# A change to a kernel

A Trainium2 kernel in raw Bass. Each change is traced through the code before it is run; then its result is given, and at the end why.

## The inputs

From the reference program:

~~~python
D_MODEL = 1024
BATCH = 1
SEQ = 256
DEPTH = 2
MIX_WIDTH = D_MODEL
HALF_W = MIX_WIDTH // 2
HEAD_DIM = 64
A_HEADS = HALF_W // (2 * HEAD_DIM)
A_QK_W = A_HEADS * 2 * HEAD_DIM
A_V_W = A_HEADS * 2 * HEAD_DIM
B_HEADS = HALF_W // HEAD_DIM
B_W = B_HEADS * HEAD_DIM
IDX_HEADS = 8
IDX_DIM = 32
DSA_TOPK = 256
C_HEADS = HALF_W // HEAD_DIM
C_W = C_HEADS * HEAD_DIM
MOBA_BLOCK = 256
MOBA_TOPK = 3
S5_GROUP_CH = 16
S5_GROUPS = HALF_W // S5_GROUP_CH
S5_STATE = 64
S5_W = S5_GROUPS * S5_GROUP_CH
ROPE_THETA = 500000.0
ROT_HEAD = HEAD_DIM // 4
ROT_IDX = IDX_DIM // 4
Q_BLOCK = 128
MOBA_QBLOCK = 64
N_GROUPS = 4
EXPERTS_PER_GROUP = 8
N_EXPERTS = N_GROUPS * EXPERTS_PER_GROUP
TOPK_FINE = 2
EXPERT_FF = 512
MOE_BLOCK = 128
NORM_EPS = 1e-6
N_EVEN = (DEPTH + 1) // 2
N_ODD = DEPTH // 2
EVEN_SPLIT = (A_QK_W, A_QK_W, A_V_W, B_W, B_W, B_W, IDX_HEADS * IDX_DIM, IDX_DIM, IDX_HEADS)
EVEN_IN = sum(EVEN_SPLIT)
ODD_SPLIT = (C_W, C_W, C_W, S5_W)
ODD_IN = sum(ODD_SPLIT)
~~~

The reference program's inputs, by name, type and shape:

~~~text
x: float32 [1, 256, 1024]
c: float32 [1, 1024]
ada_w: float32 [2, 1024, 6144]
ada_b: float32 [2, 6144]
moe_wg: float32 [2, 1024, 4]
moe_bg: float32 [2, 4]
moe_we: float32 [2, 1024, 32]
moe_be: float32 [2, 32]
moe_w1: float32 [2, 32, 1024, 512]
moe_w3: float32 [2, 32, 1024, 512]
moe_w2: float32 [2, 32, 512, 1024]
ev_w_in: float32 [1, 1024, 3368]
ev_w_out: float32 [1, 1024, 1024]
a_qn: float32 [1, 64]
a_kn: float32 [1, 64]
a_lq1: float32 [1, 64]
a_lk1: float32 [1, 64]
a_lq2: float32 [1, 64]
a_lk2: float32 [1, 64]
a_subln: float32 [1, 128]
b_qn: float32 [1, 64]
b_kn: float32 [1, 64]
b_idx_kn: float32 [1, 32]
od_w_in: float32 [1, 1024, 2048]
od_w_out: float32 [1, 1024, 1024]
c_qn: float32 [1, 64]
c_kn: float32 [1, 64]
s5_lam_re: float32 [1, 32, 64]
s5_lam_im: float32 [1, 32, 64]
s5_b_re: float32 [1, 32, 64, 16]
s5_b_im: float32 [1, 32, 64, 16]
s5_c_re: float32 [1, 32, 16, 64]
s5_c_im: float32 [1, 32, 16, 64]
s5_d: float32 [1, 32, 16]
s5_log_dt: float32 [1, 32]
s5_glu_w: float32 [1, 512, 512]
s5_glu_b: float32 [1, 512]
~~~

## The kernel

This version passes the check below. Parts that the changes do not touch are left out, as marked.

~~~python
from contextlib import ExitStack
import concourse.bass as bass
from concourse import mybir
F32 = mybir.dt.float32
I32 = mybir.dt.int32
ALU = mybir.AluOpType
ACT = mybir.ActivationFunctionType
AX = mybir.AxisListType.X
P = 128
D = 1024
KD = D // P
TOK = 256
TT = TOK // P
LAYERS = 2
NE, NG, EPG = 32, 4, 8
# ... lines 16 to 20 left out
HD = 64
# ... lines 22 to 31 left out
RING = 6
SLOT = 4096
IN0_ORDER = [6, 3, 4, 0, 1, 5, 2]
IN1_ORDER = [3, 0, 1, 2]
# ... lines 36 to 42 stand in the diff
N_MIX1 = N_MOE[0] + 3 * 32
N_ALL = N_MOE[1] + 3 * 32
def n_of(l, *what):
    return LOADS0.index(what) if l == 0 else N_MIX1 + LOADS1.index(what)
def stream():
    slot, fill, old, last, count = [], [], [], {}, [0] * RING
    for n in range(N_ALL):
        s = n % RING
        count[s] += 1
        slot.append(s)
        fill.append(count[s])
        old.append(last.get(s))
        last[s] = n
    return slot, fill, old
SLOT_OF, FILL_OF, OLD_OF = stream()
# ... lines 58 to 64 stand in the diff
    order = [(0, 0), (0, 1)]
    for e in range(1, NE):
        order += [(e, 0), (e, 1), (e - 1, 2)]
# ... lines 68 to 71 left out
    at, n = {}, 0
# ... lines 73 to 75 left out
        at[name] = (n, n + w)
# ... lines 77 to 79 left out
def build(nc, a, cst_d, out_d):
    ctx = ExitStack()
    with ctx:
        def sb(name, shape, dt=F32):
            return ctx.enter_context(nc.sbuf_tensor(name, shape, dt))
        def sem(name):
            return ctx.enter_context(nc.semaphore(name))
        ring = sb("ring", [P, RING, SLOT])
        cst = sb("cst", [P, CONST_W])
        xT = sb("xT", [P, KD, TOK])
        hT = sb("hT", [P, KD, TOK])
        htok = sb("htok", [P, TT, D])
        modrow = sb("modrow", [P, 512])
        brow = sb("brow", [48 * LAYERS, P])
        modb = sb("modb", [P, LAYERS, 48])
        modc = sb("modc", [P, LAYERS, 48])
        crep = sb("crep", [P, KD, 32])
# ... lines 97 to 117 stand in the diff
        wt = sb("wt", [P, TT, PADE])
        cnti = sb("cnti", [P, LAYERS], I32)
        WORK = 14336
        work = sb("work", [P, WORK])
        def C(name):
            lo, hi = CONST_AT[name]
            return cst[:, lo:hi]
        ident, ones, tri = C("ident"), C("ones"), C("tri")
# ... lines 126 to 139 left out
                return ap
        prow = work[0:1, 0:PROWS]
        c = Carve(TT * EV_IN)
# ... lines 143 to 153 stand in the diff
        at0 = c.at
        sqs = c(16, HD)
        c.at = at0
# ... lines 157 to 160 left out
        relu_sb = [htok[:, u_, :].rearrange("p (a b) -> p a b", a=4) for u_ in range(2)]
        c.at = TT * EV_IN + 16 * TOK
        PT = c(2, 4, P)
        c = Carve()
        z1 = c(TT, OD_QKV)
        uT = c(4, TOK)
        tmp16_1 = c(2, 16, 16)
# ... lines 168 to 180 stand in the diff
        Sd = c(4, GE * CH)
        Sw = c(4, GE * CH)
        SwT = c(2, 2, TOK)
# ... lines 184 to 188 left out
        ph = c(2, 2, TOK)
# ... lines 190 to 214 left out
        A4 = ctx.enter_context(nc.psum_tensor("A4", [P, 4, 512], F32))
        B4, B5, B6, B7 = (ctx.enter_context(nc.psum_tensor(f"B{i}", [P, 512], F32)) for i in (4, 5, 6, 7))
        TRB = [B6, B7]
        OB = [B4, B5]
        slot_full = [sem(f"slot_full{i}") for i in range(RING)]
        slot_used = sem("slot_used")
        in_cst, in_x, in_c, in_par, in_late = sem("in_cst"), sem("in_x"), sem("in_c"), sem("in_par"), sem("in_late")
        in_brow, par_rows, par_ready = sem("in_brow"), sem("param_rows"), sem("params_ready")
        s_dve, s_act, s_pool = sem("dve_chain"), sem("act_chain"), sem("pool_chain")
        x_tr = sem("x_transposed")
        x_ev = sem("output_rows")
        c_exp, c_silu, c_tr, c_ready = sem("c_exp"), sem("c_silu"), sem("c_transposed"), sem("c_ready")
        ada_done = sem("ada_rows_done")
        sq_ready, ssq_done, var_ready, sd_ready, h_ready = (sem(n) for n in ("sq_ready", "ssq_done", "var_ready", "sd_ready", "h_ready"))
        proj_done, z_ready = sem("proj_done"), sem("z_ready")
        ms_ready, sq_root = sem("ms_ready"), sem("sq_root")
        tr_done, tr_ev = sem("tr_done"), sem("tr_evacuated")
        qk_ready = sem("qk_ready")
        idx_s, idx_relu, idx_acc_s = sem("idx_logits"), sem("idx_relu"), sem("idx_accumulated")
        score, score_read, negmax, expd, attn_ready = (sem(n) for n in ("score", "score_read", "negmax", "exp_done", "attn_ready"))
        pv_done, o_ready = sem("pv_done"), sem("o_ready")
        wout_done, x_upd = sem("wout_done"), sem("x_updated")
        lam_s, lam_e = sem("lam_sums"), sem("lam_exps")
        logit_done, route_d, route_e, mask_ready, rank_done = (sem(n) for n in (
            "logit_done", "route_diff", "route_exp", "mask_ready", "rank_done"))
        class MoeSems:
            def __init__(self, tag):
                def own(name):
                    return sem(name + tag)
# ... lines 244 to 257 left out
        more = [MoeSems(f"_more{l}") for l in range(LAYERS)]
        more_full = [[sem(f"more_full{l}_{m}") for m in range(3)] for l in range(LAYERS)]
        ranks_down = [sem(f"ranks_lowered{l}") for l in range(LAYERS)]
        cnt_ready = sem("chunks_counted")
        more_over = sem("more_steps_over")
        out_s = sem("out_written")
        p5_tr, p5_dt, p5_arg, p5_sc, p5_bt, p5_lam = (sem(n) for n in ("s5_lam_T", "s5_dt", "s5_arg", "s5_sincos", "s5_bt_in", "s5_turns"))
# ... lines 265 to 270 stand in the diff
        def slot(n):
            return SLOT_OF[n]
        def fills(n):
            return 16 * FILL_OF[n]
        def used_after(n):
            if n < N_MIX1:
                return n + 1
            return N_MOE[0] + sum(what[0] != "tab" for what in LOADS1[:n - N_MIX1 + 1])
# ... lines 279 to 282 left out
        def slot_rows(n):
            return ring[:, slot(n), :].rearrange("p (k n) -> p k n", k=2)
        def slot4(n):
            return ring[:, slot(n), :].rearrange("p (k n) -> p k n", k=4)
        L0_UNITS = [(1, b, t) for t in range(TT) for b in range(4)] + [(0, b, t) for t in range(TT) for b in range(4)]
        L1_UNITS = [(2, b, t) for t in range(TT) for b in range(4)]
        N0, N1 = len(L0_UNITS), len(L1_UNITS)
        LAG_PT, LAG_PV = 3, 4
        ADA1_COLS_AT = 1
# ... lines 292 to 298 stand in the diff
            if j == ADA1_COLS_AT:
                ORDER.append("ada1c0")
        ORDER += ["oB0", "oB1", "oA0", "oA1", "h0_0", "h0_1", "h0_2", "h0_3", "ada1r1", "ada1c1", "ada1r2", "ada1c2",
                  "C0", "C1", "C2", "C3"]
        ORDER += [f"p{N0 + j}" for j in range(N1)] + ["oC0", "oC1", "h1_0", "h1_1", "h1_2", "h1_3"]
        U = {name: u for u, name in enumerate(ORDER)}
# ... lines 305 to 307 left out
        def more_chunks(eng, l, body, before=None, after=None):
# ... lines 309 to 320 left out
        def _(sp):
            def slot_free(n):
# ... lines 323 to 325 left out
                for l in range(LAYERS):
                    if 0 <= old - N_MOE[l] < 3 * NE:
                        e, m = MOE_ORDER[old - N_MOE[l]]
# ... lines 329 to 335 stand in the diff
                slot_free(n)
                sp.dma_start(dst, src).then_inc(slot_full[slot(n)], 16)
            def load_mixer(l):
                w_in, w_out = (a["ev_w_in"], a["ev_w_out"]) if l == 0 else (a["od_w_in"], a["od_w_out"])
                for q, what in enumerate(LOADS0 if l == 0 else LOADS1):
                    n = q + (0, N_MIX1)[l]
                    if what[0] == "ada":
                        r, q4 = divmod(what[2], 4)
                        load(n, slot_rows(n), a["ada_w"][what[1], 256 * q4:256 * q4 + 256, 2048 * r:2048 * r + 2048]
                             .rearrange("(k p) n -> p k n", p=P))
                    elif what[0] == "in":
                        ch = (IN0_ORDER, IN1_ORDER)[l][what[1]]
                        w = min(512, EV_IN - 512 * ch) if l == 0 else 512
# ... lines 349 to 356 stand in the diff
                        load(n, slot4(n), w_out[0, 512 * what[1]:512 * what[1] + 512, :].rearrange("(k p) n -> p k n", p=P))
            def load_moe(l):
# ... lines 359 to 361 left out
                for e, m in MOE_ORDER:
                    n = n_moe(l, e, m)
                    load(n, ring[:, slot(n), :], (w1, w3, w2)[m][NE * l + e])
                def more_loads(gb, i):
                    for j in range(GE):
                        for m, w in enumerate((w1, w3, w2)):
                            sp.wait_ge(more[l].y, gb * GE + (j + 1))
                            src = w[bass.ds(i * GE + (NE * l + j), 1)].rearrange("e p n -> p (e n)")
                            sp.dma_start(ring[:, slot(m), :], src).then_inc(more_full[l][m], 16)
                def ring_empty(c):
                    sp.wait_ge(main.y, NE * (l + 1) + 1)
                def ring_free(c):
                    sp.wait_ge(more[l].y, c * NE + (NE + 1))
                    sp.sem_inc(more_over, 1)
                more_chunks(sp, l, more_loads, before=ring_empty, after=ring_free)
            sp.dma_start(cst[:, :], cst_d).then_inc(in_cst, 16)
            sp.dma_start(htok[:, :, :], a["x"][0].rearrange("(t p) d -> p t d", p=P)).then_inc(in_x, 16)
# ... lines 379 to 382 left out
        def _(pe):
            def full(n):
                pe.wait_ge(slot_full[slot(n)], fills(n))
            units = [0]
            def pass_bank(name):
                u = units[0]
                assert ORDER[u] == name, (ORDER[u], name)
                units[0] += 1
                if u >= 2:
                    pe.wait_ge(tr_ev, u - 1)
                return TRB[u % 2]
            def tr_unit(name, parts, waits=()):
                for s, v in waits:
                    pe.wait_ge(s, v)
                bank = pass_bank(name)
# ... lines 398 to 400 left out
                ins.then_inc(tr_done, 1)
# ... lines 402 to 414 left out
            def ada_rows(l, r):
                bank = pass_bank(f"ada{l}r{r}")
                ada_part(bank, l, r, range(KD))
                pe.nop().then_inc(tr_done, 1)
# ... lines 419 to 434 left out
            def project0(ch, n, done):
                full(n)
                w = min(512, EV_IN - 512 * ch)
                for t in range(TT):
                    if done + t >= 2:
                        pe.wait_ge(z_ready, done + t - 1)
                    bank = OB[t]
# ... lines 442 to 477 left out
            def att_pv(base, j, s, b, t):
                pe.wait_ge(tr_ev, U[f"p{base + j}"] + 1)
# ... lines 480 to 502 left out
            def out_proj(l, cc):
# ... lines 504 to 507 left out
                for b in range(4):
                    for k in range(4):
                        for f in (2 * b, 2 * b + 1):
                            ins = pe.matmul(A4[:, b, TOK * (f % 2):TOK * (f % 2) + TOK],
                                            slot4(n)[:, k, P * f:P * f + P], hT[:, 4 * cc + k, :],
                                            start=(cc == 1 and k == 0 and f % 2 == 0), stop=(cc == 0 and k == 3),
                                            skip_group_check=True)
# ... lines 515 to 524 left out
            def moe(l):
# ... lines 526 to 597 left out
                pe.wait_ge(tr_ev, U[f"h{l}_3"] + 1)
# ... lines 599 to 644 left out
            pe.transpose(B4[:, 0:KD], ctmp[:, :], ident[0:KD, 0:KD]).then_inc(c_tr, 1)
            for t in range(TT):
                for h in range(2):
                    tr_unit(f"x{2 * t + h}", [htok[:, t, 512 * h + P * b:512 * h + P * b + P] for b in range(4)], [(in_x, 16)])
            for b in range(4):
                sum_squares(0, b)
            tr_unit("bias", [brow[:, :]], [(in_brow, 16)])
            parameter_rows()
# ... lines 653 to 658 stand in the diff
                    pe.wait_ge(idx_relu, 2)
                for half in range(2):
                    w = P * (t + 1)
                    for m in range(4):
                        ins = pe.matmul(A4[:, m, TOK * half:TOK * half + w], idxT[32 * m:32 * m + 32, half, P * t:P * t + P],
# ... lines 664 to 666 left out
            for q, ch in enumerate(IN0_ORDER):
# ... lines 668 to 671 left out
                if q == 2:
                    ada_columns(0, 1)
                    for t in range(TT):
                        tr_unit(f"idx{t}", [z0[:, t, 3072:3200], z0[:, t, 3200:3328], ikrep[:, t, :]], [(qk_ready, t + 1)])
                if q == 3:
                    pe.wait_ge(par_ready, 1)
# ... lines 678 to 688 stand in the diff
                            tr_unit(f"B{2 * t + h}", [z0[:, t, 1536 + 512 * h + P * b:1536 + 512 * h + P * b + P] for b in range(4)],
                                    [(qk_ready, 3 + t)])
                    index_logits(1)
            ada_rows(1, 0)
            for t in range(TT):
                for h in range(2):
                    tr_unit(f"A{2 * t + h}", [z0[:, t, 512 * h + P * b:512 * h + P * b + P] for b in range(4)], [(qk_ready, 5 + t)])
            pe.wait_ge(idx_relu, 4)
            pe.wait_ge(z_ready, 14)
            pe.wait_ge(tr_ev, U["A3"] + 1)
# ... lines 699 to 702 left out
            for s, name in ((1, "oB"), (0, "oA")):
                for t in range(TT):
                    tr_unit(f"{name}{t}", [htok[:, t, 512 * s + P * b:512 * s + P * b + P] for b in range(4)],
                            [(o_ready, 3 - 2 * s + t)])
                pe.wait_ge(tr_ev, U[f"{name}1"] + 1)
                out_proj(0, s)
            moe(0)
            for b in range(4):
                sum_squares(2, b)
# ... lines 712 to 738 stand in the diff
                pe.wait_ge(z_ready, 14 + f)
                for k in range(KD):
                    ins = pe.matmul(B5[:, 0:TOK], slot8(n)[:, k, P * f:P * f + P], hT[:, k, :],
# ... lines 742 to 751 left out
            bank = pass_bank("ada1r1")
# ... lines 753 to 760 left out
            pe.nop().then_inc(tr_done, 1)
# ... lines 762 to 770 left out
            def gate(j):
# ... lines 772 to 785 left out
                pe.wait_ge(tr_ev, U["C3"] + 1)
            pe.wait_ge(tr_ev, U["C1"] + 1)
# ... lines 788 to 792 left out
            pe.wait_ge(tr_ev, U["oC1"] + 1)
            out_proj(1, 0)
            moe(1)
            for h in range(2):
                pe.wait_ge(x_upd, 12 + 2 * (h + 1))
                for t in range(TT):
                    bank = (B4, B5, B6, B7)[2 * h + t]
# ... lines 800 to 803 left out
        def _(dve):
            count = [0]
            def link(ins):
                count[0] += 1
                ins.then_inc(s_dve, 1)
                dve.wait_ge(s_dve, count[0])
            def tt(out, a0, a1, op):
                link(dve.tensor_tensor(out, a0, a1, op))
# ... lines 812 to 815 left out
            def tell(s, n=1):
                dve.nop().then_inc(s, n)
# ... lines 818 to 827 left out
            def add_bias(l, lo, hi, done):
                dve.wait_ge(tr_ev, U[done] + 1)
# ... lines 830 to 852 left out
            def rope(v, t, n, half, cn, sn, tmp):
                cc = C(cn).rearrange("p (t a) -> p t a", t=2)[:, t, :].unsqueeze(1).to_broadcast([P, n, 2 * half])
                ss = C(sn).rearrange("p (t a) -> p t a", t=2)[:, t, :].unsqueeze(1).to_broadcast([P, n, 2 * half])
                ta, tb = tmp[:, 0, 0:n, 0:2 * half], tmp[:, 1, 0:n, 0:2 * half]
# ... lines 857 to 871 left out
            def softmax_unit(base, j, s, b, t, buf, pr):
# ... lines 873 to 877 left out
                src = A4[:, 2 * (u % 2):2 * (u % 2) + 2, 0:w]
# ... lines 879 to 929 left out
            def route(l):
# ... lines 931 to 968 left out
                tt(oh2, oh2, w2.to_broadcast([P, TT, NE]), ALU.mult)
# ... lines 970 to 974 left out
                n_tok, n_more = small[:, 250:251], small[:, 251:252]
                link(dve.tensor_reduce(n_tok, B5[:, 2 * NE:3 * NE], AX, ALU.max))
                ts(n_more, n_tok, CH + 0.5, None, ALU.is_ge)
# ... lines 978 to 983 stand in the diff
                dbase, ebase, mbase = l * NP5 * GROUPS, l * NE, l * TT * GROUPS
                def matrices(sm, col, g, made):
                    io = C("iota").unsqueeze(1).to_broadcast([P, GE, CH])
                    for t in range(TT):
                        r = rankm[:, t, bass.ds(col, GE)].unsqueeze(2).to_broadcast([P, GE, CH])
                        dve.tensor_tensor(Sd[:, g, t, :].rearrange("p (e s) -> p e s", e=GE), io, r, ALU.is_equal).then_inc(sm.mat, 1)
                    dve.wait_ge(sm.mat, made + TT)
                    for t in range(TT):
                        w = wt[:, t, bass.ds(col, GE)].unsqueeze(2).to_broadcast([P, GE, CH])
# ... lines 993 to 995 left out
                def copy_dispatched(sm, g, part, before, bank=B4):
                    dve.wait_ge(sm.disp, before + 1)
                    dst = xgT[:, g, 2 * part:2 * part + 2, :] if part < 4 else SwT[:, g, :, :]
                    dve.tensor_copy(dst, bank[:, :].rearrange("p (a b) -> p a b", a=2)).then_inc(sm.disp_ev, 1)
# ... lines 1000 to 1034 left out
                def lower_ranks(c):
                    dve.tensor_scalar(rankm[:, :, :], rankm[:, :, :], float(CH), None, ALU.subtract).then_inc(ranks_down[l], 1)
# ... lines 1037 to 1055 left out
            dve.tensor_copy(crep[:, :, :], B4[:, 0:KD].unsqueeze(2).to_broadcast([P, KD, 32])).then_inc(c_ready, 1)
            dve.wait_ge(tr_ev, U["x3"] + 1)
            for b in range(4):
                square(b)
            dve.wait_ge(tr_ev, U["bias"] + 1)
            up = modb[:, :, :].rearrange("p l (w c) -> p (l w) c", w=2)[:, :, 8:16]
# ... lines 1062 to 1074 stand in the diff
                ik = z0[:, t, 3328:3360]
                tt(sqs[:, 0, 0:32], ik, ik, ALU.mult)
                ms = small[:, 0:1]
                link(dve.tensor_reduce(ms, sqs[:, 0, 0:32], AX, ALU.add))
# ... lines 1079 to 1082 left out
                rope(ik.unsqueeze(1), t, 1, 4, "ic", "is", tmp16)
                link(dve.tensor_copy(ikrep[:, t, :].rearrange("p (r d) -> p r d", r=4), ik.unsqueeze(1).to_broadcast([P, 4, 32])))
                tell(qk_ready)
            dve.wait_ge(lam_e, 1)
            tt(lamt[:, 4:5], lamt[:, 2:3], lamt[:, 3:4], ALU.subtract)
# ... lines 1088 to 1094 stand in the diff
            tt(q(TH), q(LIM), q(DT), ALU.mult)
            tt(q(ARG), q(LRE), q(DT), ALU.mult)
            ts(q(K), q(TH), 1.0 / TWO_PI, None, ALU.mult)
            ts(q(K), q(K), MAGIC, None, ALU.add)
            ts(q(K), q(K), -MAGIC, None, ALU.add)
            stt(q(TURN), q(K), -C1, q(TH), ALU.mult, ALU.add)
            stt(q(TURN), q(K), -C2, q(TURN), ALU.mult, ALU.add)
            ts(q(TURN), q(TURN), 1.0 / TWO_PI, None, ALU.mult)
            ts(q(TC), q(TURN), 0.25, None, ALU.add)
            for x in (TURN, TC):
                y = T1
                ts(q(T1), q(x), MAGIC, None, ALU.add)
                ts(q(T1), q(T1), -MAGIC, None, ALU.add)
                tt(q(x), q(x), q(T1), ALU.subtract)
            tell(p5_arg)
# ... lines 1110 to 1115 stand in the diff
            tt(q(DEN), q(T1), q(T2), ALU.add)
            link(dve.reciprocal(q(DEN), q(DEN)))
            tt(q(T1), q(ABR), q(LRE), ALU.mult)
            tt(q(T2), q(ABI), q(LIM), ALU.mult)
            tt(q(CRE), q(T1), q(T2), ALU.add)
            tt(q(CRE), q(CRE), q(DEN), ALU.mult)
            tt(q(T1), q(ABI), q(LRE), ALU.mult)
            tt(q(T2), q(ABR), q(LIM), ALU.mult)
            tt(q(CIM), q(T1), q(T2), ALU.subtract)
            tt(q(CIM), q(CIM), q(DEN), ALU.mult)
            cre = q(CRE).unsqueeze(2).to_broadcast([P, 16, 16])
            cim = q(CIM).unsqueeze(2).to_broadcast([P, 16, 16])
            tt(Bbar[:, 0], s5b[:, 0], cre, ALU.mult)
            tt(Btmp, s5b[:, 1], cim, ALU.mult)
            tt(Bbar[:, 0], Bbar[:, 0], Btmp, ALU.subtract)
# ... lines 1131 to 1140 stand in the diff
            def set_norm(s, zr, col):
                for t in range(TT):
                    dve.wait_ge(z_ready, zr - 1 + t)
                    norm_rope(z0[:, t, col:col + SETW].rearrange("p (h d) -> p h d", h=16), t, s, sqs, tmp16)
            set_norm(1, 6, 1536)
            for t in range(TT):
                w = P * (t + 1)
                acc = selb[:, t, 0:w]
                for u in range(2 * t, 2 * t + 2):
                    dve.wait_ge(idx_relu, u + 1)
                    for m in range(4):
                        h = 4 * (u % 2) + m
                        prev = C("cb2")[:, 2 * P - w:2 * P] if h == 0 else acc
                        stt(acc, relu_sb[u % 2][:, m, 0:w], z0[:, t, 3360 + h:3361 + h], prev, ALU.mult, ALU.add)
                    tell(idx_acc_s)
                m8 = small[:, 240:248]
                for _ in range(TOPK // 8):
                    link(dve.max(m8, acc))
                    link(dve.match_replace(acc, m8, acc, SENT))
# ... lines 1160 to 1167 stand in the diff
                    softmax_unit(0, j, *units[j], sc_sb, prob)
                if j - 1 >= 8:
                    combine_unit(j - 1, *units[j - 1][1:])
                if j in (3 + LAG_PV, 7 + LAG_PV):
                    out_rows(0, (j - 3 - LAG_PV) // 4, 1, j - LAG_PV + 1, 512)
            out_rows_a(0, 12)
            out_rows_a(1, 16)
            residual(0, 0)
# ... lines 1176 to 1216 stand in the diff
                    s5_rows(q4 - 1)
            def c_norm(t):
# ... lines 1219 to 1222 left out
            dve.wait_ge(y5_read, 4)
            w0 = vv[:, 0]
            tt(w0, y5, y5, ALU.mult)
            ts(w0, w0, 0.044715, 1.0, ALU.mult, ALU.add)
            dve.tensor_tensor(w0, w0, y5, ALU.mult).then_inc(tanh_in, 1)
# ... lines 1228 to 1230 left out
            dve.tensor_tensor(gy, w0, y5, ALU.mult).then_inc(gy_ready, 1)
# ... lines 1232 to 1235 left out
            dve.tensor_tensor(hT[:, 4:8, :], gy, vv[:, 1], ALU.mult).then_inc(yo_ready, 1)
# ... lines 1237 to 1241 left out
            for h in range(2):
                for t in range(TT):
                    dve.wait_ge(x_tr, 2 * h + t + 1)
                    dve.tensor_copy(htok[:, t, 512 * h:512 * h + 512], (B4, B5, B6, B7)[2 * h + t][:, :]).then_inc(x_ev, 1)
        @block.scalar
        def _(act):
            count = [0]
            def link(ins):
                count[0] += 1
                ins.then_inc(s_act, 1)
                act.wait_ge(s_act, count[0])
# ... lines 1253 to 1260 left out
            def passed(name):
# ... lines 1262 to 1264 left out
                act.wait_ge(tr_done, u + 1)
                return TRB[u % 2]
            def tr_evac(name, dst, nb):
                src = passed(name)[:, 0:P * nb].rearrange("p (a b) -> p a b", a=nb)
                act.copy(dst, src).then_inc(tr_ev, 1)
            def ada_evac(l, what):
                if what[0] == "r":
                    act.copy(modrow[:, :], passed(f"ada{l}{what}")[:, :]).then_inc(tr_ev, 1)
                else:
                    r = int(what[1])
                    act.copy(modc[:, l, 16 * r:16 * r + 16].rearrange("p (g b) -> p g b", g=4),
                             passed(f"ada{l}{what}")[:, :].rearrange("p (b g x) -> p g b x", b=4, g=4)[:, :, :, 0]).then_inc(tr_ev, 1)
# ... lines 1277 to 1282 left out
            def att_exp(base, j, s, b, t, buf, pr):
# ... lines 1284 to 1286 left out
                if j >= 2:
                    act.wait_ge(tr_done, U[f"p{u - 2}"] + 1)
# ... lines 1289 to 1306 left out
            def moe(l):
                for h in range(2):
                    for t in range(TT):
                        src = passed(f"h{l}_{2 * h + t}")[:, :].rearrange("p (q k) -> p q k", k=KD)
                        act.copy(htok[:, t, :].rearrange("p (k q) -> p q k", k=KD)[:, 64 * h:64 * h + 64, :], src).then_inc(tr_ev, 1)
# ... lines 1312 to 1324 left out
                for q in range(NE + 1):
                    if q < NE:
                        silu(main, q, ebase + q)
                    if q:
# ... lines 1329 to 1337 stand in the diff
                            act.wait_ge(tab_out[b], 16 * (k // STAGED))
                        act.activation(piece, ph[:, v], ACT.Sin, scale=SIN_SCALE).then_inc(tab_done, 1)
                        act.wait_ge(tab_done, k + 2)
                        act.dma_start(tab_d[:, v, 2 * TOK * u:2 * TOK * u + 2 * TOK], piece.rearrange("p a b -> p (a b)")).then_inc(tab_out[b], 16)
                def more_experts(gb, i):
                    for j in range(GE):
                        e1 = gb * GE + j
# ... lines 1345 to 1352 left out
            act.copy(modb[:, :, :].rearrange("p l c -> p (l c)"), passed("bias")[:, 0:48 * LAYERS]).then_inc(tr_ev, 1)
# ... lines 1354 to 1356 left out
            def z_evac(q, t):
# ... lines 1358 to 1360 left out
                act.copy(z0[:, t, 512 * ch:512 * ch + w], OB[t][:, 0:w]).then_inc(z_ready, 1)
            def index_relu(u):
                t, half, w = u // 2, u % 2, P * (u // 2 + 1)
# ... lines 1364 to 1366 left out
                act.activation(relu_sb[u % 2][:, :, 0:w], A4[:, :, TOK * half:TOK * half + w], ACT.Relu).then_inc(idx_relu, 1)
            for q in range(7):
                for t in range(TT):
                    z_evac(q, t)
                if q == 0:
                    act.wait_ge(lam_s, 1)
                    act.activation(lamt[:, 2:4], lamt[:, 0:2], ACT.Exp).then_inc(lam_e, 1)
                    root(1, small[:, 0:1])
                    root(2, small[:, 0:1])
                if q == 1:
                    ada_evac(0, "r1")
                    act.copy(s5p[:, 0:2, :], passed("lam")[:, 0:32].rearrange("p (a b) -> p a b", a=2)).then_inc(tr_ev, 1)
                    act.activation(s5p[:, 2, :], logdt[:, :], ACT.Exp).then_inc(p5_dt, 1)
# ... lines 1380 to 1382 left out
                    act.activation(s5p[:, 10, :], s5p[:, 8, :], ACT.Sin, scale=SIN_SCALE).then_inc(p5_sc, 1)
                if q == 2:
                    ada_evac(0, "c1")
                    for t in range(TT):
                        tr_evac(f"idx{t}", idxT[:, 0:3, P * t:P * t + P], 3)
                    root(3, small[:, 0:16])
                    root(4, small[:, 0:16])
                if q == 3:
                    index_relu(0)
# ... lines 1392 to 1401 stand in the diff
                            tr_evac(f"B{2 * t + h}", qkT0[:, 8 + 4 * h:12 + 4 * h, P * t:P * t + P], 4)
                    index_relu(2)
                    index_relu(3)
                if q >= 5:
                    root(q, small[:, 0:16])
# ... lines 1407 to 1423 left out
            for f in range(4):
                act.wait_ge(proj_done, 15 + f)
                act.copy(uT[:, f, :], B5[:, 0:TOK]).then_inc(z_ready, 1)
# ... lines 1427 to 1435 left out
            for t in range(TT):
                if t:
                    act.wait_ge(tanh_in, 1)
                    act.activation(vv[:, 0], vv[:, 0], ACT.Tanh, scale=GELU_C).then_inc(tanh_out, 1)
# ... lines 1440 to 1454 left out
            for h in range(2):
                for t in range(TT):
                    act.wait_ge(x_ev, 2 * h + t + 1)
                    act.dma_start(out_d[0, P * t:P * t + P, 512 * h:512 * h + 512], htok[:, t, 512 * h:512 * h + 512]).then_inc(out_s, 16)
            act.wait_ge(out_s, 64)
        @block.gpsimd
        def _(pool):
            count = [0]
            def link(ins):
                count[0] += 1
                ins.then_inc(s_pool, 1)
                pool.wait_ge(s_pool, count[0])
# ... lines 1467 to 1471 left out
            for dst, src, slow in S5_PARAMS:
                pool.dma_start(dst, src, allow_slow_non_contiguous=slow).then_inc(in_s5, 16)
            pool.wait_ge(z_ready, 6)
            for dst, src, slow in LATE_PARAMS:
# ... lines 1476 to 1494 stand in the diff
                        chained(pool.tensor_scalar(phr, phr, -MAGIC, None, ALU.add))
                        if v == 0:
                            chained(pool.tensor_tensor(ph[:, v], ph[:, v], phr, ALU.subtract))
                            pool.nop().then_inc(ph_ready, 1)
                        else:
                            pool.tensor_tensor(ph[:, v], ph[:, v], phr, ALU.subtract).then_inc(ph_ready, 1)
                    assert step[0] <= K
# ... lines 1502 to 1521 left out
    for cn, sn, rot in (("rc", "rs", 16), ("ic", "is", 8)):
# ... lines 1523 to 1544 left out
~~~

## The check

Each version is built for the chip and then run in the instruction-level simulator with its race detector on. The run must end, and the outputs must be finite and agree with the reference within bounds. A version can fail by a data race, a semaphore race, a deadlock, NaN or inf, wrong values, a read of memory that it has not written, or a refusal by the build. The simulator fills memory that was never written with NaN and refuses most reads of bytes that still belong to an earlier tile.

## Change 1, to the kernel above

~~~diff
--- before.py
+++ after.py
@@ -36,7 +36,7 @@
 LOADS0 = ([("ada", 0, j) for j in range(4)] + [("in", 0), ("in", 1)] + [("ada", 0, j) for j in range(4, 8)]
           + [("in", 2), ("in", 3)] + [("ada", 0, j) for j in range(8, 12)] + [("in", 4), ("in", 5), ("in", 6)]
           + [("ada", 1, j) for j in range(4)] + [("out", 1), ("out", 0)])
-LOADS1 = ([("in", 0), ("tab", 0), ("tab", 1), ("in", 1)] + [("ada", 1, j) for j in (4, 5)] + [("in", 2)]
+LOADS1 = ([("in", 0), ("tab",), ("in", 1)] + [("ada", 1, j) for j in (4, 5)] + [("in", 2)]
           + [("ada", 1, j) for j in (6, 7)] + [("in", 3)] + [("ada", 1, j) for j in range(8, 12)]
           + [("glu",), ("out", 1), ("out", 0)])
 N_MOE = [len(LOADS0), len(LOADS0) + 3 * 32 + len(LOADS1)]
@@ -58,7 +58,8 @@
 CH = 64
 GE = 4
 GROUPS = NE // GE
-TURNS = NE // (2 * GE)
+TURNS = 2
+STEPS = TOK // 2
 NP5 = 5
 PADE = NE + 2 * GE
 def moe_order():
@@ -97,21 +98,22 @@
         crow = sb("crow", [KD, P])
         ctmp = sb("ctmp", [KD, P])
         PROWS = 6 * HD + 32 + 2 * HD + 4 * HD
-        prm = sb("prm", [P, PROWS])
+        KEPT = 8 * HD + 32
+        prm = sb("prm", [P, KEPT])
         gqk = prm[:, 0:6 * HD].rearrange("p (s m d) -> p s m d", s=3, m=2)
         gidx = prm[:, 6 * HD:6 * HD + 32]
         subln = prm[:, 6 * HD + 32:8 * HD + 32]
-        lrow = prm[:, 8 * HD + 32:12 * HD + 32].rearrange("p (m d) -> p m d", m=4)
         lamt = sb("lamt", [P, 8])
         wge = sb("wge", [P, LAYERS, KD, NG + NE])
         bge = sb("bge", [P, LAYERS, NG + NE])
         s5row = sb("s5row", [32, P])
         logdt = sb("logdt", [P, 16])
-        BT = sb("BT", [P, 2, 4, P])
-        CT = sb("CT", [P, 3, 4, P])
+        BT = sb("BT", [P, 2, 2, 4, P])
+        CT = sb("CT", [P, 2, 4, P])
+        K0 = sb("K0", [P, 4, 32])
         s5d = sb("s5d", [P, 4])
         glub = sb("glub", [P, 4])
-        s5p = sb("s5p", [P, 24, 16])
+        s5p = sb("s5p", [P, 20, 16])
         rstd = sb("rstd", [P, TOK])
         small = sb("small", [P, 256])
         rankm = sb("rankm", [P, TT, PADE])
@@ -143,11 +145,11 @@
         s5b = c(2, 16, 16)
         s5c = c(2, 4, HD)
         Bbar = c(2, 16, 16)
-        Bd = c(2, 16, 32)
-        Cd = c(2, 4, P)
+        Bd = c(4, 16, 32)
         Btmp = c(16, 16)
         c = Carve()
         z0 = c(TT, EV_IN)
+        Cd = z0[:, :, 1024:1536].rearrange("p v (q s) -> p v q s", q=4)
         qkT0 = c(16, TOK)
         idxT = c(4, TOK)
         selb = c(TT, TOK)
@@ -168,13 +170,16 @@
         sqs1 = c(16, HD)
         vv = c(2, 4, TOK)
         gy = c(4, TOK)
-        tab_d = nc.dram_tensor("s5_tables", (P, 2, 16 * TOK), F32, kind="Internal").ap()
-        STAGED = 4
-        mm = htok[:, :, :].rearrange("p t (a b) -> p t a b", b=TOK)
+        tab_d = nc.dram_tensor("s5_tables", (P, 2, 16 * STEPS), F32, kind="Internal").ap()
+        STAGED, PIECES = 4, 8
+        mm = htok[:, :, :].rearrange("p t (h a b) -> p (t h) a b", h=2, b=STEPS)
+        hh = vv.rearrange("p s a b -> p s (a b)").rearrange("p s (v a b) -> p s v a b", v=2, b=STEPS)
+        v5 = gy.rearrange("p a b -> p (a b)").rearrange("p (v a b) -> p v a b", v=2, b=STEPS)
         y5 = c(4, TOK)
         qkT1 = c(8, TOK)
         sc_sb1 = uT.rearrange("p (a b) c -> p a b c", a=2)
         prob1 = c(2, 2, TOK)
+        CaT = prob1.rearrange("p a b c -> p (a b c)").rearrange("p (v q s) -> p v q s", v=2, q=4)
         PT1 = c(2, 4, P)
         c = Carve()
         xgT = c(2, KD, GE * CH)
@@ -265,6 +270,7 @@
         ph_ready, tab_ready, bu_done, bu_read, prod_ready, y5_done, tab_used = (sem(n) for n in (
             "phase_ready", "tab_ready", "bu_done", "bu_read", "prod_ready", "y5_done", "tab_used"))
         tab_out = [sem(f"table_written{b}") for b in range(4)]
+        adv_ready = sem("s5_advanced")
         y5_read, tab_done, in_s5 = sem("y5_read"), sem("tables_written"), sem("in_s5")
         tanh_in, tanh_out, gy_ready, glu_done, sig_ready, yo_ready = (sem(n) for n in (
             "tanh_in", "tanh_out", "gy_ready", "glu_done", "sig_ready", "yo_ready"))
@@ -292,7 +298,7 @@
         GATE_AT = 1
         PROJ1 = [(0, 0), (0, 1), (1, 0), (1, 1), (2, 0), (2, 1)]
         ORDER = ["x0", "x1", "x2", "x3", "bias", "ada0r0", "ada0c0", "ada0r1", "lam", "ada0c1", "idx0", "idx1",
-                 "ada0r2", "bt0", "bt1", "ct0", "ct1", "ada0c2", "B0", "B1", "B2", "B3", "ada1r0", "A0", "A1", "A2", "A3"]
+                 "ada0r2", "bt0", "bt1", "bt2", "bt3", "ct0", "ct1", "k0", "ada0c2", "B0", "B1", "B2", "B3", "ada1r0", "A0", "A1", "A2", "A3"]
         for j in range(N0 + LAG_PT):
             if 0 <= j - LAG_PT < N0:
                 ORDER.append(f"p{j - LAG_PT}")
@@ -329,7 +335,7 @@
                         sp.wait_ge(main.ab if m < 2 else main.y, NE * l + e + 1 + m // 2)
                         return
                 if old >= N_MIX1 and LOADS1[old - N_MIX1][0] == "tab":
-                    sp.wait_ge(prod_ready, 8)
+                    sp.wait_ge(prod_ready, 4)
                     return
                 sp.wait_ge(slot_used, used_after(old))
             def load(n, dst, src):
@@ -349,8 +355,8 @@
                         load(n, slot8(n)[:, :, 0:w], w_in[0, :, 512 * ch:512 * ch + w].rearrange("(k p) n -> p k n", p=P))
                     elif what[0] == "tab":
                         for b in range(STAGED):
-                            sp.wait_ge(tab_out[b], 16 * (16 // STAGED))
-                        load(n, ring[:, slot(n), :], tab_d[:, what[1], :])
+                            sp.wait_ge(tab_out[b], 16 * (PIECES // STAGED))
+                        load(n, ring[:, slot(n), :], tab_d.rearrange("p v n -> p (v n)"))
                     elif what[0] == "glu":
                         load(n, slot8(n)[:, 0:4, :], a["s5_glu_w"][0].rearrange("(k p) n -> p k n", p=P))
                     else:
@@ -653,6 +659,16 @@
             pe.wait_ge(c_ready, 1)
             ada_rows(0, 0)
             ada_columns(0, 0)
+            def direct_term():
+                bank = pass_bank("k0")
+                pe.wait_ge(tr_ev, U["ct1"] + 1)
+                for v in range(2):
+                    for q4 in range(4):
+                        for jj in range(4):
+                            ins = pe.matmul(bank[32 * jj:32 * jj + 32, 32 * q4:32 * q4 + 32], Bd[:, v, 4 * q4 + jj, :],
+                                            CT[:, v, q4, 32 * jj:32 * jj + 32], start=(v == 0 and q4 == 0), stop=(v == 1),
+                                            skip_group_check=True)
+                ins.then_inc(tr_done, 1)
             def index_logits(t):
                 pe.wait_ge(tr_ev, U["idx1"] + 1)
                 if t:
@@ -678,11 +694,12 @@
                     index_logits(0)
                     ada_rows(0, 2)
                 if q == 4:
-                    for v in range(2):
+                    for v in range(4):
                         tr_unit(f"bt{v}", [Bd[:, v, 4 * q4:4 * q4 + 4, :].rearrange("p a b -> p (a b)") for q4 in range(4)],
                                 [(p5_bt, 1)])
                     for v in range(2):
                         tr_unit(f"ct{v}", [Cd[:, v, q4, :] for q4 in range(4)])
+                    direct_term()
                     ada_columns(0, 2)
                     for t in range(TT):
                         for h in range(2):
@@ -712,27 +729,32 @@
             pe.wait_ge(h_ready, 6)
             pe.wait_ge(x_upd, 8)
             def s5_input(q4):
-                if q4:
-                    pe.wait_ge(bu_read, q4)
+                if q4 > 1:
+                    pe.wait_ge(bu_read, q4 - 1)
                 for v in range(2):
-                    for jj in range(4):
-                        ins = pe.matmul(A4[:, jj, TOK * v:TOK * v + TOK],
-                                        BT[32 * jj:32 * jj + 32, v, q4, :], uT[32 * jj:32 * jj + 32, q4, :],
-                                        start=True, stop=True)
+                    for step in range(2):
+                        for jj in range(4):
+                            ins = pe.matmul(A4[:, 2 * (q4 % 2) + v, STEPS * jj:STEPS * jj + STEPS], BT[32 * jj:32 * jj + 32, 1 - step, v, q4, :],
+                                            uT[32 * jj:32 * jj + 32, q4, step:TOK:2], start=(step == 0), stop=(step == 1),
+                                            skip_group_check=True)
                 ins.then_inc(bu_done, 1)
             def s5_output(q4):
                 if q4:
                     pe.wait_ge(y5_read, q4)
-                for half in range(2):
-                    src = (mm, vv)[half]
-                    pe.wait_ge(prod_ready, 2 * q4 + half + 1)
-                    for v in range(2):
-                        for jj in range(4):
-                            which = (0, 1)[v] if half == 0 else 2
-                            ins = pe.matmul(B4[32 * jj:32 * jj + 32, 0:TOK], CT[:, which, q4, 32 * jj:32 * jj + 32],
-                                            src[:, v, jj, :], start=(half == 0 and v == 0), stop=(half == 1 and v == 1),
-                                            skip_group_check=True)
-                    ins.then_inc(y5_done, 1)
+                for jj in range(4):
+                    pe.matmul(B4[32 * jj:32 * jj + 32, 0:STEPS], K0[32 * jj:32 * jj + 32, q4, :],
+                              uT[32 * jj:32 * jj + 32, q4, 0:TOK:2], start=True, stop=False, skip_group_check=True)
+                pe.wait_ge(adv_ready, 1)
+                pe.wait_ge(prod_ready, q4 + 1)
+                for v in range(2):
+                    for jj in range(4):
+                        pe.matmul(B4[32 * jj:32 * jj + 32, 1:STEPS], CaT[:, v, q4, 32 * jj:32 * jj + 32],
+                                  hh[:, q4 % 2, v, jj, 0:STEPS - 1], start=False, stop=(v == 1), skip_group_check=True)
+                for v in range(2):
+                    for jj in range(4):
+                        ins = pe.matmul(B4[32 * jj:32 * jj + 32, STEPS:TOK], CT[:, v, q4, 32 * jj:32 * jj + 32],
+                                        hh[:, q4 % 2, v, jj, :], start=(v == 0), stop=(v == 1), skip_group_check=True)
+                ins.then_inc(y5_done, 1)
             n = n_of(1, "in", 0)
             full(n)
             for f in range(4):
@@ -978,6 +1000,18 @@
                 for q in range(2, MORE + 1):
                     stt(n_more, n_tok, q * CH + 0.5, n_more, ALU.is_ge, ALU.add)
                 dve.tensor_copy(cnti[:, l:l + 1], n_more).then_inc(cnt_ready, 1)
+            def advanced_outputs():
+                dve.wait_ge(tr_ev, U["ct1"] + 1)
+                c_re, c_im, a_re, a_im = (x[:, v].rearrange("p q (j c) -> p (q j) c", j=4) for x in (CT, CaT) for v in range(2))
+                are, aim = (s5p[:, n, :].unsqueeze(2).to_broadcast([P, 16, 32]) for n in (18, 12))
+                ta, tb = (mm[:, 2 * h:2 * h + 2].rearrange("p h a b -> p (h a b)")[:, 0:512].rearrange("p (j c) -> p j c", c=32) for h in range(2))
+                dve.tensor_tensor(ta, c_re, are, ALU.mult)
+                tt(tb, c_im, aim, ALU.mult)
+                tt(a_re, ta, tb, ALU.add)
+                dve.tensor_tensor(ta, c_im, are, ALU.mult)
+                tt(tb, c_re, aim, ALU.mult)
+                link(dve.tensor_tensor(a_im, ta, tb, ALU.subtract))
+                tell(adv_ready)
             def moe(l):
                 dve.memset(hid[0:64, :, :], 0.0)
                 route(l)
@@ -1062,13 +1096,14 @@
             ts(up, up, 1.0, None, ALU.add)
             dve.wait_ge(par_rows, 1)
             dve.tensor_copy(prm[:, 0:512], A4[:, 0, :])
-            link(dve.tensor_copy(prm[:, 512:PROWS], A4[:, 1, 0:PROWS - 512]))
+            dve.tensor_copy(prm[:, 512:KEPT], A4[:, 1, 0:KEPT - 512])
+            lp = small[:, 0:256].rearrange("p (a b) -> p a b", a=4)
+            link(dve.tensor_copy(lp, A4[:, 1, KEPT - 512:PROWS - 512].rearrange("p (a b) -> p a b", a=4)))
             tell(par_ready)
+            tt(lp[:, 0:4:2, :], lp[:, 0:4:2, :], lp[:, 1:4:2, :], ALU.mult)
+            link(dve.tensor_reduce(lamt[:, 0:2], lp[:, 0:4:2, :], AX, ALU.add))
+            tell(lam_s)
             norm_modulate(0)
-            lp = small[:, 64:192].rearrange("p (a b) -> p a b", a=2)
-            tt(lp, lrow[:, 0:4:2, :], lrow[:, 1:4:2, :], ALU.mult)
-            link(dve.tensor_reduce(lamt[:, 0:2], lp, AX, ALU.add))
-            tell(lam_s)
             for t in range(TT):
                 dve.wait_ge(z_ready, t + 1)
                 iq = z0[:, t, 3072:3328].rearrange("p (h d) -> p h d", h=8)
@@ -1088,7 +1123,7 @@
             ts(lamt[:, 4:5], lamt[:, 4:5], 0.2, None, ALU.add)
             def q(n):
                 return s5p[:, n, :]
-            LRE, LIM, DT, TH, ARG, MAG, K, TURN, TC, SN, CS, ABR, ABI, DEN, CRE, CIM, T1, T2 = range(18)
+            LRE, LIM, DT, TH, ARG, MAG, K, TURN, TC, SN, CS, ABR, ABI, DEN, CRE, CIM, T1, T2, AR, MAG2 = range(20)
             dve.wait_ge(in_s5, 16 * N_S5)
             dve.wait_ge(tr_ev, U["lam"] + 1)
             dve.wait_ge(p5_dt, 1)
@@ -1110,6 +1145,8 @@
             dve.wait_ge(p5_sc, 1)
             tt(q(ABR), q(MAG), q(CS), ALU.mult)
             tt(q(ABI), q(MAG), q(SN), ALU.mult)
+            tt(q(AR), q(MAG), q(CS), ALU.mult)
+            tt(q(MAG2), q(MAG), q(MAG), ALU.mult)
             ts(q(ABR), q(ABR), -1.0, None, ALU.add)
             tt(q(T1), q(LRE), q(LRE), ALU.mult)
             tt(q(T2), q(LIM), q(LIM), ALU.mult)
@@ -1131,10 +1168,20 @@
             tt(Bbar[:, 1], s5b[:, 1], cre, ALU.mult)
             tt(Btmp, s5b[:, 0], cim, ALU.mult)
             tt(Bbar[:, 1], Bbar[:, 1], Btmp, ALU.add)
+            are = q(AR).unsqueeze(2).to_broadcast([P, 16, 16])
+            aim = q(ABI).unsqueeze(2).to_broadcast([P, 16, 16])
+            aB = s5b
+            tt(aB[:, 0], Bbar[:, 0], are, ALU.mult)
+            tt(Btmp, Bbar[:, 1], aim, ALU.mult)
+            tt(aB[:, 0], aB[:, 0], Btmp, ALU.subtract)
+            tt(aB[:, 1], Bbar[:, 1], are, ALU.mult)
+            tt(Btmp, Bbar[:, 0], aim, ALU.mult)
+            tt(aB[:, 1], aB[:, 1], Btmp, ALU.add)
             link(dve.memset(Bd, 0.0))
             for v in range(2):
                 for gp in range(2):
-                    link(dve.tensor_copy(Bd[64 * gp:64 * gp + 64, v, :, 16 * gp:16 * gp + 16], Bbar[64 * gp:64 * gp + 64, v]))
+                    dve.tensor_copy(Bd[64 * gp:64 * gp + 64, v, :, 16 * gp:16 * gp + 16], Bbar[64 * gp:64 * gp + 64, v])
+                    link(dve.tensor_copy(Bd[64 * gp:64 * gp + 64, 2 + v, :, 16 * gp:16 * gp + 16], aB[64 * gp:64 * gp + 64, v]))
                 for gp in range(2):
                     ts(Cd[:, v, :, 64 * gp:64 * gp + 64], s5c[:, v], C("par")[:, gp:gp + 1], (1.0, -1.0)[v], ALU.mult, ALU.mult)
             tell(p5_bt)
@@ -1160,8 +1207,6 @@
                 ts(acc, acc, SENT, -BIG, ALU.not_equal, ALU.mult)
                 tt(acc, acc, C("cb2")[:, 2 * P - w:2 * P], ALU.add)
             set_norm(0, 10, 0)
-            dve.wait_ge(tr_ev, U["ct1"] + 1)
-            link(dve.tensor_scalar(CT[:, 1], CT[:, 0], -1.0, None, ALU.mult))
             units = L0_UNITS
             for j in range(N0 + 1):
                 if j < N0:
@@ -1176,41 +1221,42 @@
             norm_modulate(1)
             moe(0)
             for b in range(STAGED):
-                dve.wait_ge(tab_out[b], 16 * (16 // STAGED))
+                dve.wait_ge(tab_out[b], 16 * (PIECES // STAGED))
             norm_modulate(2)
             def s5_quad(q4):
                 dve.wait_ge(bu_done, q4 + 1)
-                cs, sn = (ring[:, slot(n_of(1, "tab", v)), 4 * TOK * q4:4 * TOK * q4 + 4 * TOK].rearrange("p (j t) -> p j t", t=TOK)
-                          for v in range(2))
-                bur, bui = A4[:, :, 0:TOK], A4[:, :, TOK:2 * TOK]
-                if q4:
-                    dve.wait_ge(y5_done, 2 * q4 - 1)
+                cs, sn = (ring[:, slot(n_of(1, "tab")), 2048 * v + 4 * STEPS * q4:2048 * v + 4 * STEPS * q4 + 4 * STEPS]
+                          .rearrange("p (j t) -> p j t", t=STEPS) for v in range(2))
+                bur, bui = (A4[:, 2 * (q4 % 2) + v, :].rearrange("p (j t) -> p j t", t=STEPS) for v in range(2))
                 dve.tensor_tensor(mm[:, 0], cs, bur, ALU.mult)
-                tt(mm[:, 1], sn, bui, ALU.mult)
-                if q4:
-                    dve.wait_ge(y5_done, 2 * q4)
-                tt(vv[:, 0], mm[:, 0], mm[:, 1], ALU.add)
-                dve.tensor_tensor(mm[:, 0], cs, bui, ALU.mult)
-                dve.tensor_tensor(mm[:, 1], sn, bur, ALU.mult).then_inc(bu_read, 1)
+                dve.tensor_tensor(mm[:, 1], sn, bui, ALU.mult)
+                dve.tensor_tensor(mm[:, 2], cs, bui, ALU.mult)
+                dve.tensor_tensor(mm[:, 3], sn, bur, ALU.mult).then_inc(bu_read, 1)
                 dve.wait_ge(bu_read, q4 + 1)
-                tt(vv[:, 1], mm[:, 0], mm[:, 1], ALU.subtract)
+                dve.tensor_tensor(v5[:, 0], mm[:, 0], mm[:, 1], ALU.add)
+                tt(v5[:, 1], mm[:, 2], mm[:, 3], ALU.subtract)
                 for v in range(2):
                     for jj in range(4):
-                        mg = s5p[:, MAG, 4 * q4 + jj:4 * q4 + jj + 1].to_broadcast([P, TOK])
-                        ins = dve.tensor_tensor_scan(vv[:, v, jj, :], mg, vv[:, v, jj, :], 0.0, ALU.mult, ALU.add)
+                        mg = s5p[:, MAG2, 4 * q4 + jj:4 * q4 + jj + 1].to_broadcast([P, STEPS])
+                        ins = dve.tensor_tensor_scan(v5[:, v, jj, :], mg, v5[:, v, jj, :], 0.0, ALU.mult, ALU.add)
                 link(ins)
-                dve.tensor_tensor(mm[:, 0], cs, vv[:, 0], ALU.mult)
-                dve.tensor_tensor(mm[:, 1], sn, vv[:, 1], ALU.mult).then_inc(prod_ready, 1)
-                dve.wait_ge(prod_ready, 2 * q4 + 1)
-                dve.tensor_tensor(vv[:, 0], sn, vv[:, 0], ALU.mult)
-                dve.tensor_tensor(vv[:, 1], cs, vv[:, 1], ALU.mult).then_inc(prod_ready, 1)
+                dve.tensor_tensor(mm[:, 0], cs, v5[:, 0], ALU.mult)
+                dve.tensor_tensor(mm[:, 1], sn, v5[:, 1], ALU.mult)
+                dve.tensor_tensor(mm[:, 2], sn, v5[:, 0], ALU.mult)
+                tt(mm[:, 3], cs, v5[:, 1], ALU.mult)
+                if q4 > 1:
+                    dve.wait_ge(y5_done, q4 - 1)
+                dve.tensor_tensor(hh[:, q4 % 2, 0], mm[:, 0], mm[:, 1], ALU.subtract)
+                dve.tensor_tensor(hh[:, q4 % 2, 1], mm[:, 2], mm[:, 3], ALU.add).then_inc(prod_ready, 1)
+                dve.wait_ge(prod_ready, q4 + 1)
             def s5_rows(q4):
-                dve.wait_ge(y5_done, 2 * q4 + 2)
-                ins = dve.scalar_tensor_tensor(y5[:, q4, :], uT[:, q4, :], s5d[:, q4:q4 + 1], B4[:, 0:TOK], ALU.mult, ALU.add)
-                ins.then_inc(y5_read, 1)
-            for v in range(2):
-                n = n_of(1, "tab", v)
-                dve.wait_ge(slot_full[slot(n)], fills(n))
+                dve.wait_ge(y5_done, q4 + 1)
+                pairs = [x[:, q4, :].rearrange("p (j s) -> p s j", s=2) for x in (y5, uT)]
+                dve.scalar_tensor_tensor(pairs[0], pairs[1], s5d[:, q4:q4 + 1], B4[:, 0:TOK].rearrange("p (s j) -> p s j", s=2),
+                                         ALU.mult, ALU.add).then_inc(y5_read, 1)
+            advanced_outputs()
+            n = n_of(1, "tab")
+            dve.wait_ge(slot_full[slot(n)], fills(n))
             for q4 in range(4):
                 s5_quad(q4)
                 if q4:
@@ -1329,9 +1375,9 @@
                         copy_y(main, q - 1, ebase + q - 1)
                     if q < NE:
                         copy_hidT(main, q, ebase + q)
-                    if l == 0 and q % 2 == 1:
-                        u, v = q // 4, q // 2 % 2
-                        k, b = q // 2, q // 2 % STAGED
+                    if l == 0 and q % 4 == 1:
+                        k, b = q // 4, q // 4 % STAGED
+                        u, v = k // 2, k % 2
                         piece = hT[:, 2 * b:2 * b + 2, :]
                         act.wait_ge(ph_ready, k + 1)
                         if k >= STAGED:
@@ -1392,10 +1438,11 @@
                     index_relu(1)
                     ada_evac(0, "r2")
                 if q == 4:
+                    for v in range(4):
+                        tr_evac(f"bt{v}", BT[:, v // 2, v % 2], 4)
                     for v in range(2):
-                        tr_evac(f"bt{v}", BT[:, v], 4)
-                    for v in range(2):
-                        tr_evac(f"ct{v}", CT[:, 2 * v], 4)
+                        tr_evac(f"ct{v}", CT[:, v], 4)
+                    tr_evac("k0", K0[:, :, :].rearrange("p a b -> p (a b)").unsqueeze(1), 1)
                     ada_evac(0, "c2")
                     for t in range(TT):
                         for h in range(2):
@@ -1476,19 +1523,19 @@
                 pool.dma_start(dst, src, allow_slow_non_contiguous=slow).then_inc(in_late, 16)
             TURN = 7
             pool.wait_ge(x_upd, 4)
-            time = C("time").unsqueeze(1).to_broadcast([P, 2, TOK])
+            time = C("time")[:, 0:TOK:2].unsqueeze(1).to_broadcast([P, 4, STEPS])
             K = 7
             with pool.Fori(0, TURNS) as i:
                 for u in range(2):
                     pool.wait_ge(tab_done, i * 4 + (2 * u + 1))
-                    turn = s5p[:, TURN, bass.ds(i * 4 + 2 * u, 2)].unsqueeze(2).to_broadcast([P, 2, TOK])
+                    turn = s5p[:, TURN, bass.ds(i * 8 + 4 * u, 4)].unsqueeze(2).to_broadcast([P, 4, STEPS])
                     step = [0]
                     def chained(ins):
                         step[0] += 1
                         ins.then_inc(s_pool, 1)
                         pool.wait_ge(s_pool, i * (2 * K) + (K * u + step[0]))
                         pool.sem_inc(more_over, 1)
-                    chained(pool.tensor_tensor(ph[:, 1], time, turn, ALU.mult))
+                    chained(pool.tensor_tensor(ph[:, 1].rearrange("p a b -> p (a b)").rearrange("p (a b) -> p a b", b=STEPS), time, turn, ALU.mult))
                     chained(pool.tensor_scalar(ph[:, 0], ph[:, 1], 0.25, None, ALU.add))
                     for v in range(2):
                         chained(pool.tensor_scalar(phr, ph[:, v], MAGIC, None, ALU.add))
~~~

### Trace

1. Hunks in order.
- LOADS1: two `("tab", v)` loads become one `("tab",)`. TURNS 2, STEPS 128.
- Buffers: prm is cut to 544 columns; BT gains a set; CT loses one; K0 is new; s5p has 20 rows.
- Carve: Bd doubles, Cd moves into z0 columns 1024:1536; hh lies on vv, v5 on gy, CaT on prob1, and mm is re-cut.
- adv_ready is new; ORDER gains bt2, bt3, k0.
- SP: tab waits change to prod_ready 4 and tab_out 32.
- PE: direct_term is new; s5_input and s5_output are rewritten (A4 banks, B4).
- DVE: advanced_outputs, early lambda rows, AR/MAG2/aB, new s5_quad and s5_rows.
- ACT: eight table pieces, more evacuations. Pool: even times, four groups per phase.

2. Does the single table load match its writers? Pool runs i=0,1 and u=0,1, with `bass.ds(i * 8 + 4 * u, 4)` giving groups 0, 4, 8, 12. ACT at q=1,5,...,29 has k=0..7, u=k//2, v=k%2, and writes 512 columns at 512u of a 2048-wide half. Each tab_out[b] receives two increments of 16, so 32 is met. The load is 2×2048=4096 columns, a full SLOT. DVE reads at `2048 * v + 4 * STEPS * q4`, the same layout. Pool's waits of 1, 3, 5, 7 on tab_done keep the old formula, and `act.wait_ge(tab_done, k + 2)` still advances by one per piece. Pool's increments of more_over halve; any waiter on it is in left-out lines.

3. Can the ring block? LOADS0 has 25 entries, so N_MIX1=121; the table is n=122 and its slot is reused by n=128, which is ada 1/7. SP stops there until prod_ready 4. The four increments come from the four quads. Previously SP stopped one entry earlier in weights, at ada 1/6. PE therefore gets every weight it had before that point, plus ada 1/6, whose slot follows in0.

4. Do Bd and Cd collide with anything? EV_IN=3368, so the overlay starts at 6736: s5b, s5c, Bbar at 512 each, Bd 8272..10320, Btmp to 10576. That equals the old total. qkT0 rows 8..15 start at 8784 and overlap Bd, but ACT writes them only after `passed` for B0, a later PE unit than k0, so direct_term has finished reading. Cd occupies chunk 2 of z0. IN0_ORDER puts chunk 2 at q=6, and its evacuation follows PE work issued after the ct transposes; matmuls complete in program order. The WAR closes there.

5. Is direct_term's accumulation sound? The output is quadrant jj, columns 32*q4. `start=(v == 0 and q4 == 0)` gives one clear per quadrant; later q4 find clear bits and overwrite, and v=1 adds. K0 comes out as [in, out], which fits its use as lhsT. The wait on ct1 precedes the reads of CT. PE, ACT and ORDER all run bt0..bt3, ct0, ct1, k0, ada0c2.

6. Is the algebra right? The state at odd tokens is a²h + aB·u_even + B·u_odd; `BT[..., 1 - step, ...]` picks aB for even tokens. AR is saved before ABR loses 1. MAG2 is MAG squared. CaT has c_re·are + c_im·aim and c_im·are − c_re·aim, correct because CT's second part carries −Im. Even outputs take K0·u plus CaT times the preceding state, columns 1..127.

7. Are advanced_outputs' places free? ta and tb lie in htok; DVE has passed its own copies of dispatched tokens and norm_modulate(2), both downstream of PE's reads in the expert phase (the exact dispatch lines are left out). CaT is on prob1, which layer-1 attention uses only after DVE waits `y5_read` 4. PE waits adv_ready before reading CaT.

8. Early lambda rows: A4 bank 1 columns 32..288 are the 256 values, copied into small's full 256 columns. The product and reduce are linked before norm_modulate, so later use of small comes after.

9. Now s5_input. `A4[:, 2 * (q4 % 2) + v, STEPS * jj:STEPS * jj + STEPS]` puts all four jj in one 2 KiB bank, all 128 partitions. The loop order is v, step, jj, with `start=(step == 0)`. Does a later start disturb an open group? The Trainium skill on PSUM states that a first_mm matmul clears the written bits over the whole bank in every quadrant it writes, and that a matmul without it overwrites where the bit is clear.

10. Run q4=0, v=0, bank 0:
- step 0, jj=0: start, writes columns 0:128, bits set there.
- step 0, jj=1: start clears the whole bank's bits, including 0:128; sets 128:256.
- step 0, jj=2: clears again; sets 256:384.
- step 0, jj=3: clears again; only 384:512 remain set.
- step 1, jj=0: start=False, bits clear at 0:128, so B·u_odd overwrites aB·u_even.
- step 1, jj=1 and jj=2: likewise overwritten.
- step 1, jj=3: bits set, adds correctly.

Three of every four group pairs lose the even tokens' input. The same holds for v=1 and for q4=1, 2 and 3. `skip_group_check=True` keeps the group check quiet. The old form used start=True and stop=True on single matmuls, so its clears harmed nothing. No line re-seeds or adds the lost term.

11. A second matter in the same place: the four jj operands sit at row tiles 32*jj and now share one bank, where the old code gave each its own bank. The skill on PSUM says two writes from different row tiles of one tiling mode into one bank × quadrant collide on the chip. Whether the simulator models that between two TensorE writes is not shown; the lost sums need no overlap in time.

12. s5_output by contrast: K0 starts in separate quadrants, the CaT matmuls add on set bits, and only then does `start=(v == 0)` clear each quadrant for columns 128:256. The even half is already complete. s5_rows unpairs halves as (s j) against token 2j+s, correct. For hh, buffer q4%2 is reused after `y5_done` q4−1, which covers output q4−2.

13. Weighing: the cleared bits are certain on every schedule and leave finite data in PSUM. The scan would run on inputs lacking aB·u_even for 12 of 16 group pairs, so later even and odd tokens of the S5 branch would be wrong by an ordinary-sized term, and layer 1's output with them. The row-tile conflict ranks below it as only possible in the simulator. The forecast is finite but wrong values.

Verdict before the run: it gives wrong values (chance of passing: 5 in 100).

### Result

The version failed with a data race.

~~~text
PsumBankConflict: PSUM bank conflict (core 0): PE WRITE(A4) and the earlier PE WRITE(A4) both use PSUM bank 0, partitions 0-31, and nothing orders them: the earlier instruction is PE instruction #1865 and engine PE is only synchronized with PE instructions through #1864. PSUM collision: two Tensor Engine matmuls from different row tiles (stationary operands at SBUF partitions 0 and 32, tiling mode 32x128) write the same PSUM bank quadrant (partitions 0-127 and 0-127) without ordering. The PE array runs different row tiles of one tiling mode concurrently; on trn2 this is NRT error 1004 (PSUM_COLLISION) at 4 or more fp32 columns per matmul and silently wrong sums at 1-2 columns.
Prior Instruction I-3451 :  PE Matmult wait:S[z_ready]>=18 out=[dt.float32@A4_set:[[2048, 128], [1, 128]]] in=[dt.float32@work_set+3072:[[14336, 32], [2, 128]], dt.float32@BT_set+1024:[[2048, 32], [1, 128]]] start_tensor_calc=True stop_tensor_calc=False tile_size=(32, 128) tile_position=(0, 0) 
Current Instruction I-3452 :  PE Matmult out=[dt.float32@A4_set+128:[[2048, 128], [1, 128]]] in=[dt.float32@work_set+461824:[[14336, 32], [2, 128]], dt.float32@BT_set+66560:[[2048, 32], [1, 128]]] start_tensor_calc=True stop_tensor_calc=False tile_size=(32, 128) tile_position=(32, 0) 
~~~

## Trying a fix

Step 11 names this fault: I-3451 and I-3452 are the jj=0 and jj=1 matmuls of `s5_input`, row tiles 0 and 32, both writing A4 bank 0. Giving row tile jj bank jj also cures step 10's lost sums; the banks then carry one quad, so `bu_read` must reach q4.

~~~diff
--- before.py
+++ after.py
@@ -730,10 +730,10 @@
             pe.wait_ge(x_upd, 8)
             def s5_input(q4):
-                if q4 > 1:
-                    pe.wait_ge(bu_read, q4 - 1)
+                if q4:
+                    pe.wait_ge(bu_read, q4)
                 for v in range(2):
                     for step in range(2):
                         for jj in range(4):
-                            ins = pe.matmul(A4[:, 2 * (q4 % 2) + v, STEPS * jj:STEPS * jj + STEPS], BT[32 * jj:32 * jj + 32, 1 - step, v, q4, :],
+                            ins = pe.matmul(A4[:, jj, STEPS * v:STEPS * v + STEPS], BT[32 * jj:32 * jj + 32, 1 - step, v, q4, :],
                                             uT[32 * jj:32 * jj + 32, q4, step:TOK:2], start=(step == 0), stop=(step == 1),
                                             skip_group_check=True)
@@ -1228,5 +1228,5 @@
                 cs, sn = (ring[:, slot(n_of(1, "tab")), 2048 * v + 4 * STEPS * q4:2048 * v + 4 * STEPS * q4 + 4 * STEPS]
                           .rearrange("p (j t) -> p j t", t=STEPS) for v in range(2))
-                bur, bui = (A4[:, 2 * (q4 % 2) + v, :].rearrange("p (j t) -> p j t", t=STEPS) for v in range(2))
+                bur, bui = (A4[:, :, STEPS * v:STEPS * v + STEPS] for v in range(2))
                 dve.tensor_tensor(mm[:, 0], cs, bur, ALU.mult)
                 dve.tensor_tensor(mm[:, 1], sn, bui, ALU.mult)
~~~

Each bank now takes one row tile, and its v=1 start comes after the v=0 sum is complete, so both steps add. The K0 row tiles already write separate quadrants. `s5_quad` raises `bu_read` before any wait on its own output, so the stricter wait should not deadlock. The risk is a later fault hidden by this stop, in the B4 accumulation or the overlaid buffers; a pass is more likely. Chance of passing: 79 in 100.

The patched version passed the check.

The pass confirms that the bank conflict is gone and the outputs agree, though the patched version was not run on a chip. The patch cures the fault by placement. It gives up the change's two alternating A4 buffers: `s5_input(q4)` now waits until quad q4-1 has been read out, which the shared banks require. `hh` still alternates by `q4 % 2`. The three changed places, in two hunks, were tested together, so none is proven alone.

## Why change 1 failed

The deciding rule, stated by the message and by the Trainium skill on PSUM, is that different row tiles of one tiling mode may not write one bank and quadrant concurrently; disjoint columns and queue order do not help. Before the change, `A4[:, jj, TOK * v:TOK * v + TOK]` gave each row tile its own bank. A chip would be harmed: at 128 columns the skill page gives error 1004. The failing version was not run on one.

The trace in hindsight. Step 11 had the exact pair but set it aside: "Whether the simulator models that between two TensorE writes is not shown". Step 13 then ranked it "only possible". The check names a race detector and lists a data race among the failures, and the run reports the PSUM bank conflict as one. The missing order is fixed in the code on every schedule, so a detector can stop at the second matmul, long before outputs are compared. Step 13 weighed certainty of wrong sums instead of which fault is met first.

The second fault, cleared written bits in steps 9 and 10, follows from the skill page, but the run stopped before it could show, so its effect was not seen. The patched version does not have it. In bank `jj`, v=0 completes both steps before v=1's `start` clears the bits, and v=1's own two steps then share columns 128:256.

To carry over. When a change repacks PSUM outputs of matmuls of one tiling mode whose operands start at different 32-partition rows, check that each row tile keeps its own bank or quadrant, or that a wait or an explicit drain orders the writes. Check too that no `start` falls inside another open group of the same bank and quadrant.
